# A change to a kernel

A Trainium2 kernel in raw Bass. Each change is traced through the code before it is run; then its result is given, and at the end why.

## The inputs

From the reference program:

~~~python
D_MODEL = 2048
BATCH = 1
SEQ = 256
DEPTH = 1
CHUNK = 64
N_META = 16
Q_BLOCK = 128
EPS = 1e-6
D_SSM = D_MODEL // 2
SSM_GROUP = 16
N_SSM_GROUPS = D_SSM // SSM_GROUP
SSM_STATE = 64
DT_MIN = 1e-3
DT_MAX = 1e-1
MLA_HEADS = 8
QK_NOPE = 128
QK_ROPE = 64
V_HEAD = 128
Q_LORA = 512
KV_LORA = 256
D_ATTN = MLA_HEADS * V_HEAD
ROPE_BASE = 10000.0
D_MIX = D_SSM + D_ATTN
D_IN = D_SSM + Q_LORA + KV_LORA + QK_ROPE
D_FF = 5504
CONV_W = 3
_first_inputs = first_inputs
_narrow_inputs = first_inputs
DEPTH_2 = 2
HEAD_DIM = 128
N_MIXERS = 4
HEADS_PER_MIXER = D_MODEL // HEAD_DIM // N_MIXERS
GROUP_WIDTH = HEADS_PER_MIXER * HEAD_DIM
MIX_WIDTH = N_MIXERS * GROUP_WIDTH
ROPE_THETA = 500000.0
ROPE_FRACTION = 4
NSA_KV_WIDTH = HEAD_DIM
NSA_CMP_BLOCK = 32
NSA_CMP_STRIDE = 16
NSA_CMP_HIDDEN = 256
NSA_SLC_BLOCK = 64
NSA_TOPK = 16
NSA_LOCAL_BLOCKS = 2
NSA_WINDOW = 512
DIFF_QK_DIM = HEAD_DIM // 2
D_FF_2 = 5632
CONV_WIDTH = 3
NEG_INF = -1e30
FORCE_SCORE = 1e9
def setup_inputs(seed=0):
    out = dict(first_inputs(seed))
    for name, value in second_inputs(seed + 1).items():
        if name != "x":
            out[name + "_2"] = value
    return out
def setup_inputs(seed=0):
    import zlib
    import numpy as np
    out = dict(_drawn_inputs(seed))
    spreads = {}
    factors = {'lam_re': 3.229,
     'norm_mix_pre_2': 8.0,
     'norm_mix_post_2': 8.0,
     'norm_mlp_pre_2': 8.0,
     'norm_mlp_post_2': 8.0,
     'nsa_pe_k_2': 8.0,
     'nsa_pe_v_2': 8.0,
     'nsa_cmp_k1_2': 8.0,
     'nsa_cmp_k2_2': 8.0,
     'nsa_cmp_v1_2': 8.0,
     'nsa_cmp_v2_2': 7.11,
     'fox_forget_bias_2': 8.0,
     'diff_lambda_2': 8.0,
     'diff_norm_2': 64.0,
     'mlp_conv_b_2': 28.234}
    for name, (base, spread) in spreads.items():
        noise = np.random.default_rng([zlib.crc32(name.encode()), seed]).standard_normal(out[name].shape)
        drawn = base * np.exp(spread * noise) if base else spread * noise
        out[name] = jnp.asarray(drawn.astype(out[name].dtype))
    for name, factor in factors.items():
        out[name] = (out[name] * factor).astype(out[name].dtype)
    return out
~~~

## The kernel

This version passes the check below. Parts that the changes do not touch are left out, as marked.

~~~python
import math
from contextlib import ExitStack
import concourse.bass as bass
import numpy as np
from concourse import mybir
F32 = mybir.dt.float32
F32R = mybir.dt.float32r
ALU = mybir.AluOpType
ACT = mybir.ActivationFunctionType
P = 128
D = 2048
DC = D // P
TILE = 2048
RAW = 4
# ... lines 15 to 47 left out
def mixer_plan():
    plan, uses, banks, slots = [], {}, 0, 0
    def put(kind, k, halves, wide=TILE):
# ... lines 51 to 65 left out
    for kind in "dcb":
        if kind == "c":
            for k in range(8):
                put("cmp", k, 1)
            use(1, *(("cmp", k) for k in range(4)))
            use(1, *(("cmp", k) for k in range(4, 8)))
# ... lines 72 to 85 left out
    for k in range(4):
        put("w2", k, 0)
        use(4, ("w2", k))
# ... lines 89 to 111 left out
    for kind, count, each in (("glu", TILES1["glu"], 0), ("w_out", TILES1["w_out"], 2)):
# ... lines 113 to 118 left out
        for kind, ks, wide in (("up", range(2 * at, 2 * (at + np_)), TILE), ("dn", range(DC * p, DC * (p + 1)), np_ * P)):
# ... lines 120 to 127 left out
N2 = len(PLAN2)
NM2 = PLAN2.index(("up", 0, TILE, None, None))
FIRST2 = (0, NM2)
# ... lines 131 to 154 left out
for _name, _n in (("ident", 128), ("ones", 128), ("rot_h", 128), ("rot_d", 128), ("cos_h", 256), ("sin_h", 256),
                  ("cos_d", 256), ("sin_d", 256), ("causal", 256), ("tri_ge", 128), ("tri_le", 256),
                  ("past", 384), ("past_neg", 384), ("cmp", 32), ("cmp01", 2 * 16)):
# ... lines 158 to 183 left out
R_WHI = R_RAW + RAW * TILE * 4
R_X = R_WHI + RAW * TILE * 4
# ... lines 186 to 194 left out
def build(nc, ins, outs, dbg=None, upto=None):
    ctx = ExitStack()
    with ctx:
        b = Builder(nc, ctx)
        assert R_S + 24000 < R_END, (R_S, R_END)
        sem = lambda n: ctx.enter_context(nc.semaphore(n))
        w_loaded = [sem(f"w_loaded{s}") for s in range(RAW)]
        w_hi = sem("w_hi")
        w_lo = sem("w_lo")
        w_used = sem("w_used")
        bank_free = sem("bank_free")
        stream_sems = [*w_loaded, w_hi, w_lo, w_used, bank_free]
        raw = b.at("raw", [P, RAW, TILE], R_RAW)
        whi = b.at("whi", [P, RAW, TILE], R_WHI, F32R)
        wlo = b.at("wlo", [P, RAW, TILE], R_RAW, F32R)
        eps = b.at("eps", [P, 1], R_END - 64)
        unused = b.at("unused", [P, 1], R_END - 32)
        G = [ctx.enter_context(nc.psum_tensor(f"gemm{s}", [P, 512], F32)) for s in range(RAW)]
        A = [ctx.enter_context(nc.psum_tensor(f"att{s}", [P, 512], F32)) for s in range(4)]
        stream = ins["stream"]
        class Phase:
# ... lines 216 to 226 left out
            def __exit__(self, *a):
                self.ctx.__exit__(*a)
                if a[0] is not None:
# ... lines 230 to 339 left out
        with Phase("front") as ph:
# ... lines 341 to 358 left out
            slot = lambda n: n % RAW
# ... lines 360 to 365 left out
            def _(sp):
                clear_old(sp)
                def load(n):
                    if n >= RAW:
                        sp.wait_ge(w_used, n - (RAW - 1))
# ... lines 371 to 392 left out
                for n in range(RAW, NB + RAW):
# ... lines 394 to 397 left out
                for n in range(NB + RAW, NB + 4 + RAW):
                    load(n)
                b.issued = NB + 4 + RAW
# ... lines 401 to 478 left out
            def _(pe):
# ... lines 480 to 563 left out
                def side(n):
                    c, odd = divmod(n - S0, 2)
                    if odd:
                        if 0 <= c < 8:
                            turn_v(c)
                        if 0 <= c - 1 < 8:
                            readout(c - 1)
                        if 0 <= c < 8:
                            feed(c)
                    else:
                        if 0 <= c - 2 < 8:
                            turn_y(c - 2)
                        if 0 <= c < 8:
                            taps(c)
                            turn_b(c)
                            shift(c)
                            turn_u(c)
                pe.wait_ge(c_in, 32)
                for n in range(2):
                    pe.wait_ge(w_lo, n + 1)
# ... lines 584 to 596 left out
                for n in range(2, 15):
                    pe.wait_ge(w_lo, n + 1)
# ... lines 599 to 608 left out
                    side(n)
                for i in range(3):
                    n = 15 + i
                    pe.wait_ge(w_lo, n + 1)
# ... lines 613 to 628 left out
                    side(n)
                pe.wait_ge(w_lo, 19)
# ... lines 631 to 652 left out
                side(18)
                pe.wait_ge(w_lo, 20)
# ... lines 655 to 667 left out
                side(19)
# ... lines 669 to 703 left out
                def glu(t, part):
                    n = NB + t
                    if part == 0:
                        pe.wait_ge(w_lo, n + 1)
# ... lines 708 to 721 left out
                for s in range(U + 3):
# ... lines 723 to 728 left out
                    if s in LATE:
                        side(20 + LATE.index(s))
# ... lines 731 to 733 left out
            def _(act):
                def hi(n):
                    act.wait_ge(w_loaded[slot(n)], 16 * (n // RAW + 1))
                    if n >= RAW:
                        act.wait_ge(w_used, n - (RAW - 1))
                    wide = TILE if n < NB else PLAN1[n - NB][2]
                    act.copy(whi[:, slot(n), 0:wide], raw[:, slot(n), 0:wide]).then_inc(w_hi, 1)
# ... lines 741 to 778 left out
                def side(n):
                    c, odd = divmod(n - S0, 2)
                    if odd:
                        if 0 <= c < 8:
                            keep_ub(c)
                        if 0 <= c - 1 < 8:
                            keep_vp(c - 1)
                    else:
                        if 0 <= c - 2 < 6:
                            finish(c - 2)
                        if 0 <= c < 8:
                            keep_b(c)
                            keep_t(c)
                            keep_v(c)
# ... lines 793 to 801 left out
                for c in range(DC):
# ... lines 803 to 806 left out
                    if c == 3:
                        hi(0)
# ... lines 809 to 811 left out
                    if c == 7:
                        hi(1)
                hi(2)
# ... lines 815 to 817 left out
                for n in range(NB):
                    if n >= 1:
                        hi(n + 2)
# ... lines 821 to 840 left out
                    side(n)
# ... lines 842 to 875 left out
                for s in range(U + 3):
# ... lines 877 to 880 left out
                    if s in LATE:
                        side(20 + LATE.index(s))
# ... lines 883 to 893 left out
                    if s in (5, 9, 18, 21):
                        hi(22 + (5, 9, 18, 21).index(s))
# ... lines 896 to 900 left out
            def _(dve):
# ... lines 902 to 906 left out
                def lo(n):
                    wide = TILE if n < NB else PLAN1[n - NB][2]
                    dve.wait_ge(w_hi, n + 1)
                    dve.tensor_tensor(wlo[:, slot(n), 0:wide], raw[:, slot(n), 0:wide], whi[:, slot(n), 0:wide].bitcast(F32),
                                      ALU.subtract).then_inc(w_lo, 1)
# ... lines 912 to 1016 left out
                def side(n):
                    c, odd = divmod(n - S0, 2)
                    if odd:
                        if 0 <= c < 8:
                            states(c)
                    else:
                        if 0 <= c < 8:
                            keep_taps(c)
                        if 0 <= c < 7:
                            b_powers(c + 1)
                        if c - 2 in (6, 7):
                            copy_y(c - 2)
# ... lines 1029 to 1044 left out
                for c in range(DC):
                    dve.wait_ge(x_high, c + 1)
                    low(xl[:, c, :], xT[:, c, :], gain("mix", c), xh[:, c, :]).then_inc(x_low, 1)
                    if c == 3:
                        lo(0)
                    if c == 7:
                        lo(1)
                    if c == 11:
                        factors()
                lo(2)
# ... lines 1055 to 1057 left out
                for n in range(15):
                    if n >= 1:
                        lo(n + 2)
# ... lines 1061 to 1072 left out
                    else:
                        side(n)
                    if n in LATE_AT:
                        rotations(dve, 1, tmp_late, late_part, late_to, LATE_SPANS, *LATE_AT[n])
                for i in range(3):
                    lo(17 + i)
# ... lines 1079 to 1095 left out
                    side(15 + i)
# ... lines 1097 to 1101 left out
                for i in range(5):
                    if i == 3:
                        side(18)
# ... lines 1105 to 1118 left out
                side(19)
# ... lines 1120 to 1161 left out
                for s in range(U + 4):
# ... lines 1163 to 1168 left out
                    if s in (9, 13, 16, 19, 22, 25):
                        lo(20 + (9, 13, 16, 19, 22, 25).index(s))
                    if s in LATE:
                        side(20 + LATE.index(s))
# ... lines 1173 to 1209 left out
        with Phase("back") as ph:
# ... lines 1211 to 1217 left out
            slot = lambda n: n % RAW
# ... lines 1219 to 1222 left out
            def _(sp):
                clear_old(sp)
                for n in range(b.issued, N1 + RAW):
                    if n == NB + 24 + RAW:
                        sp.dma_start(c2[:, :], ins["const2"][:, HEAD:NC2]).then_inc(c_loaded, 16)
                    if n == N1 - DC + 2 + RAW:
# ... lines 1229 to 1231 left out
                    sp.wait_ge(w_used, n - (RAW - 1))
                    sp.dma_start(raw[:, slot(n), 0:wide_of(n)], stream[n][:, 0:wide_of(n)]).then_inc(w_loaded[slot(n)], 16)
                b.issued = N1 + RAW
# ... lines 1235 to 1242 left out
            def _(pe):
# ... lines 1244 to 1262 left out
                for t in range(2):
                    pe.wait_ge(w_lo, NB + 5 + t)
# ... lines 1265 to 1279 left out
                for t in range(2, DC):
                    pe.wait_ge(w_lo, NB + 5 + t)
# ... lines 1282 to 1286 left out
                for n in range(NB + 20, N1):
                    kind, k, wide = PLAN1[n - NB]
                    use = USE1[kind, k]
                    if kind == "up":
                        pe.wait_ge(w_lo, n + 1)
# ... lines 1292 to 1307 left out
                    if c == 0:
                        for i in range(2):
                            pe.wait_ge(w_lo, n + i + 1)
# ... lines 1311 to 1318 left out
                    elif c >= 2:
                        pe.wait_ge(w_lo, n + 1)
# ... lines 1321 to 1337 left out
            def _(act):
                def hi(n):
                    act.wait_ge(w_loaded[slot(n)], 16 * (n // RAW + 1))
                    act.wait_ge(w_used, n - (RAW - 1))
                    act.copy(whi[:, slot(n), 0:wide_of(n)], raw[:, slot(n), 0:wide_of(n)]).then_inc(w_hi, 1)
# ... lines 1343 to 1361 left out
                for c in range(DC):
                    if c < 15 or True:
                        hi(NB + 6 + c)
# ... lines 1365 to 1371 left out
                for n in range(NB + 20, N1):
                    kind, k, wide = PLAN1[n - NB]
                    use = USE1[kind, k]
                    hi(n + 2)
# ... lines 1376 to 1392 left out
                    elif k // DC == last:
# ... lines 1394 to 1401 left out
            def _(dve):
                def lo(n):
                    dve.wait_ge(w_hi, n + 1)
                    dve.tensor_tensor(wlo[:, slot(n), 0:wide_of(n)], raw[:, slot(n), 0:wide_of(n)],
                                      whi[:, slot(n), 0:wide_of(n)].bitcast(F32), ALU.subtract).then_inc(w_lo, 1)
# ... lines 1407 to 1442 left out
                for c in range(DC):
                    lo(NB + 6 + c)
# ... lines 1445 to 1448 left out
                for n in range(NB + 20, N1):
                    kind, k, wide = PLAN1[n - NB]
                    use = USE1[kind, k]
                    if kind == "up":
                        j, odd = divmod(k, 2)
                        if k == 0:
                            lo(n + 2)
                            invert(rstd_f[:, :], 3)
                            dve.wait_ge(inverted, 3)
                        if odd:
# ... lines 1459 to 1463 left out
                            lo(n + 2)
# ... lines 1465 to 1469 left out
                        else:
# ... lines 1471 to 1478 left out
                            if k:
                                lo(n + 2)
# ... lines 1481 to 1488 left out
                    if p < last or c < DC - 2:
                        lo(n + 2)
# ... lines 1491 to 1503 left out
                    if p == last and c == DC - 2:
                        lo(n + 2)
# ... lines 1506 to 1509 left out
        cur.update(c=c2, map=C2)
# ... lines 1511 to 1569 left out
        def half_units():
# ... lines 1571 to 1583 left out
            for h in range(4):
                for i in range(2):
                    q = slice(i * P, (i + 1) * P)
                    nk = (i + 1) * P
                    units.append(dict(scores=[(q4a[:, h, q], kcmp[:, :], 0)], nk=CMPW, mask=cst("cmp", 32)[:, i * CMPW:(i + 1) * CMPW],
# ... lines 1589 to 1610 left out
        def layer(l):
# ... lines 1612 to 1615 left out
            for u in units:
                recips += 2 if u["factor"] is not None else 1
# ... lines 1618 to 1629 left out
            n0 = N1 + l * N2
            u0 = U1 + l * USES2
            n_all = N1 + LAYERS * N2
            with Phase(f"layer{l}") as ph:
                (swapped, by_cos, by_sin, added, padded, summed, high, low, gated, fx, fe, fl_, lm, hidden, hidden_t,
                 hidden_hi, hidden_lo, scored, masked, expd, inv, normed, turned, copied, valued, taken_hi, taken, squared,
                 rms_sum, d_rooted, chain, d_high, d_low, part_done, z_scored, z_abs, z_log, z_plus, z_cut, z_masked, z_sum, z_arg,
                 z_weigh, z_value, z_high, z_low, y_squared, y_summed, rooted, inverted, scaled, joined, x_high, x_low,
                 x_squared, x_summed, r_turned, u_copied, u_scaled, ident, conv, acted, hid_done, f_high, f_low, d_half,
                 halved, v_loaded, gathered, spread) = (ph.sem(k) for k in (
                     "swapped", "by_cos", "by_sin", "added", "padded", "summed", "high", "low", "gated", "fx", "fe", "fl", "lm",
                     "hidden", "hidden_t", "hidden_hi", "hidden_lo", "scored", "masked", "expd", "inv", "normed", "turned",
                     "copied", "valued", "taken_hi", "taken", "squared", "rms_sum", "d_rooted", "chain", "d_high", "d_low",
                     "part_done", "z_scored", "z_abs", "z_log", "z_plus", "z_cut", "z_masked", "z_sum", "z_arg", "z_weigh",
                     "z_value", "z_high", "z_low", "y_squared", "y_summed", "rooted", "inverted", "scaled", "joined", "x_high",
                     "x_low", "x_squared", "x_summed", "r_turned", "u_copied", "u_scaled", "ident", "conv", "acted", "hid_done",
                     "f_high", "f_low", "d_half", "halved", "v_loaded", "gathered", "spread"))
                slot = lambda n: (n0 + n) % RAW
                bank = lambda use: G[(u0 + use) % 4]
                wide_of = lambda n: PLAN2[n % N2][2]
                gain = lambda name, c: v2[:, V2[name] + c:V2[name] + c + 1]
                up_at = [sum(PASSES2[:p]) for p in range(len(PASSES2))]
                pass_of = lambda j: max(p for p in range(len(PASSES2)) if up_at[p] <= j)
                F2 = sum(PASSES2)
                @ph.block.sync
                def _(sp):
                    clear_old(sp)
                    for n in range(max(0, b.issued - n0), min(N2 + RAW, n_all - n0)):
                        if n == NM2 + 2 * F2 + 2 * DC + RAW:
# ... lines 1659 to 1665 stand in the diff
                @ph.block.gpsimd
                def _(pool):
                    def join(e):
                        for c in range(DC):
                            pool.wait_ge(scaled, DC * e + c + 1)
                            pool.tensor_tensor(X(c), X(c), scaled_y[:, c % 4, :], ALU.add).then_inc(joined, 1)
                    join(0)
                    pool.memset(kvc[:, :, T2:T1], 0.0)
                    pool.memset(tbh[:, :, 512:BW].bitcast(F32), 0.0)
                    pool.memset(tbl[:, :, 512:BW].bitcast(F32), 0.0)
                    pool.memset(hidh[:, :, :].bitcast(F32), 0.0)
                    pool.memset(hidl[:, :, :].bitcast(F32), 0.0).then_inc(padded, 1)
                    for c in range(14):
                        pool.wait_ge(bank_free, u0 + rope_after[c] + 1)
                        if c >= 2:
                            pool.wait_ge(added, c - 1)
                        pool.tensor_tensor(rope_a[:, c % 2, :], rope_in[c], cst(rope_of(c)[1], T2), ALU.mult).then_inc(by_cos, 1)
                    join(1)
                @ph.block.tensor
                def _(pe):
                    def sum_y(c, e):
                        pe.wait_ge(y_squared, DC * e + c + 1)
# ... lines 1688 to 1701 left out
                    def join(e):
                        n = FIRST2[e]
# ... lines 1704 to 1708 left out
                        for i in range(2):
                            if (e, i) != (0, 1):
                                pe.wait_ge(w_lo, n0 + n + i + 1)
                            pe.wait_ge(bank_free, u0 + use + i - 3)
                        for c in range(DC):
                            if (e, c) == (0, DC // 2):
                                pe.wait_ge(w_lo, n0 + n + 2)
# ... lines 1716 to 1801 left out
                    def side(z):
                        if z is None:
                            return
                        if z < 6:
                            turn_rope(z)
                        if z == 8:
                            pe.wait_ge(lm, 1)
                            pe.matmul(A[2][:, 0:2], cst("ones", 128), lamb[:, 0:2], start=True, stop=True).then_inc(lm, 1)
                        if Z_ROPE <= z < Z_ROPE + 8:
                            turn_rope(z - Z_ROPE + 6)
                        s = z - Z_UNIT
                        if 0 <= s < U:
                            scores(s)
                        if 2 <= s < U + 2:
                            turn(s - 2)
                        if 3 <= s < U + 3:
                            value(s - 3)
                        n = z - Z_NORM
                        if 1 <= n < 5:
                            pe.wait_ge(squared, n)
                            if n >= 3:
                                pe.wait_ge(d_rooted, n - 2)
                            pe.matmul(A[n % 2][:, 0:T2], cst("ones", 128), sqd[:, n - 1, :], start=True, stop=True).then_inc(rms_sum, 1)
                        q, odd = divmod(z - Z_STICK, 2)
                        if odd and 0 <= q < 6:
                            stick(q)
# ... lines 1828 to 1834 left out
                    for n, (kind, k, wide, mid, end) in enumerate(PLAN2):
                        if n in FIRST2:
                            join(FIRST2.index(n))
                        if n in FIRST2 or n - 1 in FIRST2:
                            continue
                        pe.wait_ge(w_lo, n0 + n + 1)
                        use = USE2[kind, k]
                        wh = lambda lo, cnt: whi[:, slot(n), lo:lo + cnt]
                        wl = lambda lo, cnt: wlo[:, slot(n), lo:lo + cnt]
                        if kind in "abcd":
                            pe.wait_ge(bank_free, u0 + use - 3)
                            for c in range(DC):
                                if c == 8:
                                    side(mid)
# ... lines 1849 to 1854 left out
                        elif kind in ("at", "bv", "cv", "dv"):
# ... lines 1856 to 1858 left out
                            for e in range(2):
                                if e == 1:
                                    side(mid)
# ... lines 1862 to 1868 left out
                        elif kind == "cmp":
# ... lines 1870 to 1875 left out
                                rows = slice((8 * q + j) * CMPW, (8 * q + j) * CMPW + P)
                                pe.matmul(bank(use)[:, 0:256], tbh[:, a, rows], wh(j * 256, 256), start=(q == 0 and j == 0), stop=False)
                                pe.matmul(bank(use)[:, 0:256], tbh[:, a, rows], wl(j * 256, 256), start=False, stop=False)
                                m = pe.matmul(bank(use)[:, 0:256], tbl[:, a, rows], wh(j * 256, 256), start=False, stop=(q == 3 and j == 7))
                            m.then_inc(w_used, 1)
                            if k == 4:
                                turn_hidden(0, USE2["turn", 0])
                        elif kind == "cmp2":
                            pe.wait_ge(bank_free, u0 + use - 3)
                            pe.wait_ge(hidden_lo, 2)
                            out = bank(use)[:, 0:CMPW]
                            for hc in range(2):
                                pe.matmul(out, wh(hc * 256, P), hidh[:, hc, 0:CMPW], start=(hc == 0), stop=False)
                                pe.matmul(out, wh(hc * 256, P), hidl[:, hc, 0:CMPW], start=False, stop=False)
                                pe.matmul(out, wl(hc * 256, P), hidh[:, hc, 0:CMPW], start=False, stop=(hc == 1))
                            out = bank(use)[:, 128:256]
                            for hc in range(2):
                                pe.matmul(out, hidh[:, 2 + hc, :], wh(hc * 256 + P, P), start=(hc == 0), stop=False)
                                pe.matmul(out, hidh[:, 2 + hc, :], wl(hc * 256 + P, P), start=False, stop=False)
                                m = pe.matmul(out, hidl[:, 2 + hc, :], wh(hc * 256 + P, P), start=False, stop=(hc == 1))
                            m.then_inc(w_used, 1)
                        elif kind == "w1":
# ... lines 1898 to 1905 stand in the diff
                            m.then_inc(w_used, 1)
                        elif kind == "w2":
                            if k == 0:
                                pe.wait_ge(z_low, 4)
                            for e in range(4):
                                pe.wait_ge(bank_free, u0 + use + e - 3)
                                for j in range(4):
                                    lo = (4 * e + j) * P
                                    pe.matmul(bank(use + e)[:, 0:T2], wh(lo, P), fh2[:, 4 + j, :], start=(j == 0), stop=False)
                                    pe.matmul(bank(use + e)[:, 0:T2], wh(lo, P), fl2[:, 4 + j, :], start=False, stop=False)
                                    m = pe.matmul(bank(use + e)[:, 0:T2], wl(lo, P), fh2[:, 4 + j, :], start=False, stop=(j == 3))
                                m.then_inc(part_done, 1)
                                if 4 * k + e >= 2:
                                    sum_y(4 * k + e - 2, 0)
                            pe.wait_ge(part_done, 4 * k + 4)
                            pe.sem_inc(w_used, 1)
                            if k == 3:
                                sum_y(DC - 2, 0)
                                sum_y(DC - 1, 0)
                        elif kind == "up":
                            pe.wait_ge(bank_free, u0 + use - 3)
                            for c in range(DC):
                                m = pair_step(use, n, c, c, DC, xp2)
                            m.then_inc(w_used, 1)
                        elif kind == "dn":
                            p, c = divmod(k, DC)
                            np_ = PASSES2[p]
                            if c == 0:
                                for i in range(2):
                                    pe.wait_ge(w_lo, n0 + n + i + 1)
# ... lines 1936 to 1943 left out
                            elif c >= 2:
# ... lines 1945 to 1960 left out
                        side(end)
# ... lines 1962 to 1964 left out
                def _(act):
                    def hi(n):
                        if n0 + n >= n_all:
                            return
                        wide = wide_of(n)
                        act.wait_ge(w_loaded[slot(n)], 16 * ((n0 + n) // RAW + 1))
                        act.wait_ge(w_used, n0 + n - (RAW - 1))
                        act.copy(whi[:, slot(n), 0:wide], raw[:, slot(n), 0:wide]).then_inc(w_hi, 1)
# ... lines 1973 to 2017 left out
                    def side(z):
                        if z is None:
                            return
                        if z == 4:
                            act.wait_ge(bank_free, u0 + USE2["at", 0] + 2)
                            act.activation(gates[:, :, :], tok[:, :, 256:268], ACT.Sigmoid).then_inc(gated, 1)
                        if z == 6:
                            act.preload_act_table_set("natural_log_exp_and_others")
                            act.wait_ge(fx, 2)
                            act.activation(flog[:, 1, :], flog[:, 1, :], ACT.Exp, scale=-1.0).then_inc(fe, 1)
                            act.wait_ge(fe, 1)
                            act.activation(flog[:, 1, :], flog[:, 1, :], ACT.Ln, bias=1.0).then_inc(fe, 1)
                        if z == 8:
                            act.wait_ge(lm, 2)
                            act.activation(lamb[:, 2:4], A[2][:, 0:2], ACT.Exp).then_inc(lm, 1)
                        s = z - Z_UNIT
                        if 2 <= s < U + 2:
                            copy_turned(s - 2)
                        if 0 <= s < U:
                            weigh(s)
                        if 3 <= s < U + 3:
                            take(s - 3)
                        n = z - Z_NORM
                        if 0 <= n < 4:
                            if n == 0:
                                act.wait_ge(taken, 8)
                                act.wait_ge(scored, U)
                            act.activation(sqd[:, n, :], od[:, n, :], ACT.Square).then_inc(squared, 1)
                        if 2 <= n < 6:
                            act.wait_ge(rms_sum, n - 1)
                            act.activation(sqd[:, n - 2, :], A[(n - 1) % 2][:, 0:T2], ACT.Sqrt, bias=eps[:, 0:1],
                                           scale=1.0 / 128).then_inc(d_rooted, 1)
                        if 3 <= n < 7:
                            act.wait_ge(chain, 2 * (n - 3) + 3)
                            act.activation(fh2[:, 12 + n - 3, :], odn[:, n - 3, :], ACT.Copy).then_inc(d_high, 1)
                        q, odd = divmod(z - Z_STICK, 2)
                        if odd and 0 <= q < 6:
                            stick(q)
# ... lines 2056 to 2065 left out
                    def join(e):
# ... lines 2067 to 2070 left out
                        hi(FIRST2[e] + 2)
                        pre = ("mix_pre", "mlp_pre")[e]
                        for c in range(DC):
                            if c == 12:
                                hi(FIRST2[e] + 3)
# ... lines 2076 to 2078 left out
                                act.wait_ge(x_summed, DC * e + c - 7)
                            act.activation(sq_x[:, c % 8, :], X(c), ACT.Square).then_inc(x_squared, 1)
                        root(rstd_x[:, :], A[1][:, 0:T2], x_summed, DC * e + DC)
                    def up(n, k):
                        j, odd = divmod(k, 2)
                        if odd:
                            act.wait_ge(conv, 2 * k)
                            act.activation(ac[:, j % 2, :], cg[:, j % 2, :], ACT.Gelu_apprx_tanh).then_inc(acted, 1)
                        elif j not in up_at:
                            high_f(j - 1)
                        act.wait_ge(w_used, n0 + n + 1)
                        if k >= 2:
                            act.wait_ge(conv, 2 * (k - 1))
                        act.activation(whole[:, k % 2, :], bank(USE2["up", k])[:, T2:2 * T2], ACT.Copy).then_inc(u_copied, 1)
                        act.wait_ge(u_scaled, k + 1)
                        if odd and j >= 2:
                            act.wait_ge(hid_done, j - 1)
                        dst = (cg, cv)[odd][:, j % 2, :]
                        col = j + F2 * odd
                        act.activation(dst, whole[:, k % 2, :], ACT.Identity, bias=gain("conv_b", col), scale=gain("conv2", col)).then_inc(ident, 1)
                        if odd and j + 1 in (*up_at, F2):
                            high_f(j)
                    def high_f(j):
                        act.wait_ge(hid_done, j + 1)
                        act.activation(fh2[:, j - up_at[pass_of(j)], :], hid[:, j % 2, :], ACT.Copy).then_inc(f_high, 1)
                    for n, (kind, k, wide, mid, end) in enumerate(PLAN2):
                        if n in FIRST2:
# ... lines 2106 to 2113 stand in the diff
                            p, c = divmod(k, DC)
                            if p == 0:
                                act.wait_ge(w_used, n0 + n + 1)
                                act.activation(y2[:, c, :], bank(USE2[kind, k])[:, T2:2 * T2], ACT.Copy).then_inc(d_half, 1)
                            if p == len(PASSES2) - 1:
                                if c == 0:
                                    act.activation(unused[:, :], eps[:, :], ACT.Sqrt)
                                square_y(c, 1, USE2[kind, k] + 1)
                        if kind == "w2":
                            if k == 0:
                                act.activation(unused[:, :], eps[:, :], ACT.Sqrt)
                            for e in range(4):
                                square_y(4 * k + e, 0, USE2[kind, k] + e + 1)
                        side(mid)
                        if kind == "cmp" and k in (3, 7):
                            a = k // 4
                            act.wait_ge(w_used, n0 + n + 1)
                            act.activation(hidg[:, a, :], bank(USE2["cmp", k])[0:CMPW, 0:256], ACT.Gelu_apprx_tanh).then_inc(hidden, 1)
                        side(end)
                @ph.block.vector
                def _(dve):
                    def lo(n):
                        if n0 + n >= n_all:
                            return
                        wide = wide_of(n)
                        dve.wait_ge(w_hi, n0 + n + 1)
                        dve.tensor_tensor(wlo[:, slot(n), 0:wide], raw[:, slot(n), 0:wide],
                                          whi[:, slot(n), 0:wide].bitcast(F32), ALU.subtract).then_inc(w_lo, 1)
                    def turn_rope(c):
                        dve.wait_ge(swapped, c + 1)
                        if c >= 2:
                            dve.wait_ge(added, c - 1)
                        dve.tensor_tensor(rope_b[:, c % 2, :], A[c % 2][:, 0:T2], cst(rope_of(c)[2], T2), ALU.mult).then_inc(by_sin, 1)
                        dve.wait_ge(by_sin, c + 1)
                        dve.wait_ge(by_cos, c + 1)
                        dve.tensor_tensor(rope_to[c], rope_a[:, c % 2, :], rope_b[:, c % 2, :], ALU.add).then_inc(added, 1)
                    def blocks(a):
                        if a == 0:
                            dve.wait_ge(padded, 1)
                            dve.wait_ge(bank_free, u0 + USE2["a", 5] + 1)
                        else:
                            dve.wait_ge(low, 1)
                        src = kvc[:, a, :]
                        windows = bass.AP(src.tensor, src.offset, [list(src.ap[0]), [1, 32], [16, CMPW]])
# ... lines 2158 to 2193 left out
                    def weigh(u):
# ... lines 2195 to 2198 left out
                        if x["factor"] is not None:
# ... lines 2200 to 2207 left out
                        dve.tensor_scalar(Pr[:, u % 3, 0:x["nk"]], Pr[:, u % 3, 0:x["nk"]], r, keep, ALU.mult,
                                          *([ALU.mult] if keep is not None else [])).then_inc(normed, 1)
# ... lines 2210 to 2250 left out
                    def side(z):
                        if z is None:
                            return
                        if z < 6:
                            turn_rope(z)
                        if z in (0, 2):
                            blocks(z // 2)
                        if z == 5:
                            forget()
                        if z == 9:
                            forget_end()
                        if Z_ROPE <= z < Z_ROPE + 8:
                            turn_rope(z - Z_ROPE + 6)
                        s = z - Z_UNIT
                        if 0 <= s < U:
                            mask(s)
                        if 1 <= s < U + 1:
                            weigh(s - 1)
                        if 3 <= s < U + 3:
                            take(s - 3)
                        n = z - Z_NORM
                        if 2 <= n < 6:
                            h = n - 2
                            dve.wait_ge(d_rooted, h + 1)
                            dve.reciprocal(sqd[:, h, :], sqd[:, h, :]).then_inc(chain, 1)
                            dve.wait_ge(chain, 2 * h + 2)
                            dve.scalar_tensor_tensor(out=odn[:, h, :], in0=od[:, h, :], scalar=lamb[:, 6:7], in1=sqd[:, h, :],
                                                     op0=ALU.mult, op1=ALU.mult).then_inc(chain, 1)
                        if 3 <= n < 7:
                            h = n - 3
                            dve.wait_ge(d_high, h + 1)
                            dve.tensor_tensor(fl2[:, 12 + h, :], odn[:, h, :], fh2[:, 12 + h, :].bitcast(F32), ALU.subtract).then_inc(d_low, 1)
                        q, odd = divmod(z - Z_STICK, 2)
                        if odd and 0 <= q < 6:
                            stick(q)
# ... lines 2286 to 2291 left out
                    def split_half(n, h):
                        at = slice(h * TILE // 2, (h + 1) * TILE // 2)
                        dve.wait_ge(w_hi, n0 + n + 1)
# ... lines 2295 to 2298 left out
                    def join(e):
# ... lines 2300 to 2302 left out
                        for c in range(DC):
                            if DC * e + c >= 4:
                                dve.wait_ge(joined, DC * e + c - 3)
                            dve.scalar_tensor_tensor(out=scaled_y[:, c % 4, :], in0=y2[:, c, :], scalar=gain(post, c), in1=A[2][:, 0:T2],
                                                     op0=ALU.mult, op1=ALU.mult).then_inc(scaled, 1)
                            if c == 4 and e == 0:
                                split_half(1, 1).then_inc(w_lo, 1)
                            if c == 12:
                                lo(FIRST2[e] + 2)
                            if c >= 2:
                                low_x(c - 2, e)
                        low_x(DC - 2, e)
                        low_x(DC - 1, e)
                        lo(FIRST2[e] + 3)
                        invert(rstd_x[:, :], 2 * e + 2)
                    def low_f(j):
                        dve.wait_ge(f_high, j + 1)
                        at = j - up_at[pass_of(j)]
                        dve.tensor_tensor(fl2[:, at, :], hid[:, j % 2, :], fh2[:, at, :].bitcast(F32), ALU.subtract).then_inc(f_low, 1)
                    def up(n, k):
                        j, odd = divmod(k, 2)
                        use = USE2["up", k]
# ... lines 2325 to 2330 stand in the diff
                        if k == 0:
                            dve.wait_ge(inverted, 4)
# ... lines 2333 to 2339 stand in the diff
                                                 op0=ALU.mult, op1=ALU.add).then_inc(conv, 1)
                        dve.wait_ge(conv, 2 * k + 1)
                        dve.scalar_tensor_tensor(out=dst[:, 2:T2], in0=u[:, 0:T2 - 2], scalar=gain("conv0", col), in1=dst[:, 2:T2],
                                                 op0=ALU.mult, op1=ALU.add).then_inc(conv, 1)
                        if odd:
                            dve.wait_ge(acted, j + 1)
                            dve.wait_ge(conv, 2 * k + 2)
                            dve.tensor_tensor(hid[:, j % 2, :], ac[:, j % 2, :], dst, ALU.mult).then_inc(hid_done, 1)
                            if j + 1 in (*up_at, F2):
                                low_f(j)
                    def down(n, k):
                        p, c = divmod(k, DC)
                        use = USE2["dn", k]
                        y = y2[:, c, :]
                        if p == 0:
                            dve.wait_ge(d_half, c + 1)
                            dve.tensor_tensor(y, bank(use)[:, 0:T2], y, ALU.add).then_inc(bank_free, 1)
                            return
                        dve.wait_ge(w_used, n0 + n + 1)
                        dve.tensor_tensor(y, y, bank(use)[:, 0:T2], ALU.add).then_inc(halved, 1)
                        dve.wait_ge(halved, DC * (p - 1) + c + 1)
                        dve.tensor_tensor(y, y, bank(use)[:, T2:2 * T2], ALU.add).then_inc(bank_free, 1)
# ... lines 2362 to 2366 left out
                    def evac(n, kind, k):
                        use = USE2[kind, k]
                        dve.wait_ge(w_used, n0 + n + 1)
                        out = bank(use)[:, 0:T2]
                        if kind == "a":
# ... lines 2372 to 2375 left out
                            elif k < 6:
# ... lines 2377 to 2380 left out
                        elif kind in ("b", "c", "d"):
# ... lines 2382 to 2389 left out
                        elif kind == "at" and k == 2:
# ... lines 2391 to 2393 left out
                        elif kind in ("bv", "cv", "dv") and k == 3:
# ... lines 2395 to 2398 left out
                                dve.tensor_scalar(v4[:, e, :], bank(use + e)[:, :], rstd_t[:, e:e + 1], None, ALU.mult).then_inc(bank_free, 1)
                        elif kind == "cmp2":
                            dve.tensor_copy(kcmp[:, :], bank(use)[:, 0:CMPW])
                            dve.tensor_copy(vcmp[:, :], bank(use)[0:CMPW, 128:256]).then_inc(bank_free, 1)
                        elif kind == "w1":
                            if k == 0:
                                dve.wait_ge(valued, U)
                                dve.wait_ge(d_high, 4)
                            dve.tensor_scalar(y2[:, k, :], out, 1.0, None, ALU.mult).then_inc(bank_free, 1)
                    def split_hidden(a):
                        turned_ = bank(USE2["turn", a])[:, 0:2 * CMPW].rearrange("p (e c) -> p e c", e=2)
                        dve.wait_ge(hidden_t, a + 1)
                        dve.tensor_scalar(hidh[:, 2 * a:2 * a + 2, 0:CMPW], turned_, 1.0, None, ALU.mult).then_inc(hidden_hi, 1)
                        dve.wait_ge(hidden_hi, a + 1)
                        dve.tensor_tensor(hidl[:, 2 * a:2 * a + 2, 0:CMPW], turned_, hidh[:, 2 * a:2 * a + 2, 0:CMPW].bitcast(F32),
                                          ALU.subtract).then_inc(hidden_lo, 1)
                        dve.wait_ge(hidden_lo, a + 1)
                        dve.sem_inc(bank_free, 1 + a)
                    for n, (kind, k, wide, mid, end) in enumerate(PLAN2):
                        if n in FIRST2:
                            join(FIRST2.index(n))
                        if kind == "up":
# ... lines 2421 to 2427 stand in the diff
                            if late and n < N2 - 1:
                                lo(n + 2)
                            elif late and n0 + N2 < n_all:
                                split_half(n + 2, 0)
                            continue
                        if n == 4:
                            dve.wait_ge(r_turned, 1)
                            dve.tensor_copy(rstd_t[:, :], A[3][:, 0:2]).then_inc(r_turned, 1)
                        side(mid)
                        if kind == "cmp" and k == 4:
                            split_hidden(0)
                        if (kind, k) == ("c", 0):
                            split_hidden(1)
                        if kind == "w2":
                            for e in range(4):
# ... lines 2443 to 2448 stand in the diff
                            dve.wait_ge(hidden_lo, 2)
                            dve.sem_inc(bank_free, 1)
                        side(end)
        for l in range(LAYERS):
            layer(l)
        with Phase("store") as ph:
            rooted, inverted, spread, scaled, joined, own_scaled, own_joined, stored = (ph.sem(k) for k in (
                "rooted", "inverted", "spread", "scaled", "joined", "own_scaled", "own_joined", "stored"))
            own = [c for c in range(DC) if c % 3 == 2]
            given = [c for c in range(DC) if c % 3 != 2]
            slot_of = lambda k: G[k // 2 % 4][:, k % 2 * T2:k % 2 * T2 + T2]
            @ph.block.scalar
            def _(act):
                act.activation(root_t, A[0][:, 0:2], ACT.Sqrt, bias=eps[:, 0:1], scale=1.0 / D).then_inc(rooted, 1)
            @ph.block.tensor
            def _(pe):
                pe.wait_ge(inverted, 1)
                for i in range(2):
                    m = pe.matmul(A[2][:, i * P:i * P + P], root_t[:, i:i + 1].to_broadcast([P, P]), cst("ident", P), start=True, stop=True)
                m.then_inc(spread, 1)
            @ph.block.vector
            def _(dve):
# ... lines 2471 to 2517 left out
def lay_out(x):
# ... lines 2519 to 2533 left out
    for l in range(LAYERS):
# ... lines 2535 to 2556 left out
        assert len(t) == N2
# ... lines 2558 to 2646 left out
_SHAPES = dict(stream=(N1 + LAYERS * N2, P, TILE), hT=(P, DC * T1), vec1=(P, NV1), s5=(P, 96 + 2560),
# ... lines 2648 to 2663 left out
~~~

## The check

Each version is built for the chip and then run in the instruction-level simulator with its race detector on. The run must end, and the outputs must be finite and agree with the reference within bounds. A version can fail by a data race, a semaphore race, a deadlock, NaN or inf, wrong values, a read of memory that it has not written, or a refusal by the build. The simulator fills memory that was never written with NaN and refuses most reads of bytes that still belong to an earlier tile.

## Change 1, to the kernel above

~~~diff
--- before.py
+++ after.py
@@ -1659,7 +1659,7 @@
                             sp.wait_ge(conv, 4 * F2)
                             sp.dma_start(v2[:, :], ins["vec2"][l + 1]).then_inc(v_loaded, 16)
                         wide = wide_of(n)
-                        sp.wait_ge(w_used, n0 + n - (RAW - 1))
+                        sp.wait_ge(w_lo, n0 + n - (RAW - 1))
                         sp.dma_start(raw[:, slot(n), 0:wide], stream[n0 + n][:, 0:wide]).then_inc(w_loaded[slot(n)], 16)
                     b.issued = min(n0 + N2 + RAW, n_all)
                     sp.wait_ge(v_loaded, 16)
@@ -1898,8 +1898,9 @@
                             pe.wait_ge(bank_free, u0 + use - 3)
                             if k == 0:
                                 pe.wait_ge(taken, groups)
-                                pe.wait_ge(d_low, 4)
                             for j, c in enumerate(W1_CHUNKS):
+                                if k == 0 and c >= 12:
+                                    pe.wait_ge(d_low, c - 11)
                                 pe.matmul(bank(use)[:, 0:T2], wh(j * P, P), fh2[:, c, :], start=(j == 0), stop=False)
                                 pe.matmul(bank(use)[:, 0:T2], wh(j * P, P), fl2[:, c, :], start=False, stop=False)
                                 m = pe.matmul(bank(use)[:, 0:T2], wl(j * P, P), fh2[:, c, :], start=False, stop=(j == 11))
@@ -2106,8 +2107,9 @@
                             join(FIRST2.index(n))
                             if kind == "up":
                                 act.activation(unused[:, :], eps[:, :], ACT.Gelu_apprx_tanh)
-                        if n not in FIRST2 and n - 1 not in FIRST2:
-                            hi(n + 2)
+                            hi(n + 4)
+                        elif n - 1 not in FIRST2 and n + 1 not in (FIRST2[1], N2):
+                            hi(n + 3)
                         if kind == "up":
                             up(n, k)
                         if kind == "dn":
@@ -2325,6 +2327,8 @@
                         u = whole[:, k % 2, :]
                         dst = (cg, cv)[odd][:, j % 2, :]
                         col = j + F2 * odd
+                        if k == 1:
+                            lo(n + 3)
                         dve.wait_ge(u_copied, k + 1)
                         dve.tensor_tensor(u, bank(use)[:, 0:T2], u, ALU.add).then_inc(bank_free, 1)
                         dve.wait_ge(bank_free, u0 + use + 1)
@@ -2333,7 +2337,7 @@
                         dve.tensor_tensor(u, u, rstd_x[:, :], ALU.mult).then_inc(u_scaled, 1)
                         if not odd and j not in up_at:
                             low_f(j - 1)
-                        if n not in FIRST2 and n - 1 not in FIRST2:
+                        if k > 2:
                             lo(n + 2)
                         dve.wait_ge(ident, k + 1)
                         dve.scalar_tensor_tensor(out=dst[:, 1:T2], in0=u[:, 0:T2 - 1], scalar=gain("conv1", col), in1=dst[:, 1:T2],
@@ -2421,7 +2425,8 @@
                             up(n, k)
                             continue
                         late = kind == "dn" and k >= len(PASSES2) * DC - 2
-                        if n not in FIRST2 and n - 1 not in FIRST2 and not late:
+                        inside = kind == "w2" and k < 3
+                        if n not in FIRST2 and n - 1 not in FIRST2 and not late and not inside:
                             lo(n + 2)
                         if kind == "dn":
                             down(n, k)
@@ -2443,6 +2448,8 @@
                                 c = 4 * k + e
                                 dve.wait_ge(part_done, c + 1)
                                 dve.tensor_tensor(y2[:, c, :], y2[:, c, :], bank(USE2[kind, k] + e)[:, 0:T2], ALU.add).then_inc(bank_free, 1)
+                                if inside and e == 1:
+                                    lo(n + 2)
                         else:
                             evac(n, kind, k)
                         if (kind, k) == ("c", 0):
~~~

### Trace

1. The hunks in order.
- H1, `sync` in `layer`: the gate on the load of tile n into `raw[:, slot(n)]` changes from `w_used` to `w_lo`, with the same threshold `n0 + n - (RAW - 1)`.
- H2, PE `w1`: one `d_low >= 4` before the chunk loop becomes `d_low >= c - 11` for c >= 12 when k == 0. It touches `fh2`, `fl2` and `d_low`.
- H3, ACT main loop: `hi(n + 2)` becomes `hi(n + 4)` at a join tile and `hi(n + 3)` elsewhere, with n - 1 in FIRST2 and n + 1 in (FIRST2[1], N2) excluded. It touches `whi` and `w_hi`.
- H4, DVE `up`: `lo(n + 3)` is added at k == 1. It touches `wlo` and `w_lo`.
- H5, DVE `up`: `lo(n + 2)` now runs only for k > 2.
- H6, DVE main loop: `inside` leaves out the early `lo(n + 2)` for `w2` with k < 3.
- H7, DVE `w2`: that `lo(n + 2)` comes after the add of e == 1.

2. H1, the bytes. `raw = b.at("raw", [P, RAW, TILE], R_RAW)` and `wlo = b.at("wlo", [P, RAW, TILE], R_RAW, F32R)` have the same base and shape. Slot s of `raw` is slot s of `wlo`. `lo(n)` subtracts in place: it reads `raw[:, slot(n)]`, writes `wlo[:, slot(n)]` and increments `w_lo`. The slot must then hold the low part until the PE has read it.

3. H1, the counts. `w_lo` reaches g + 1 when `lo` of global tile g has finished, and `w_used` reaches g + 1 when the PE has finished with tile g. The load of global tile g + 4 goes into slot g % 4. The old wait was `w_used >= g + 1`, so tile g was consumed. The new wait is `w_lo >= g + 1`, so the low part of tile g has only been written. It covers the DVE write, and also the ACT read of `raw`, because `lo` waits for `w_hi`. Is the PE read covered? The PE's own wait for tile g is `pe.wait_ge(w_lo, n0 + n + 1)`, which is the same value. SP and PE are released by the same increment.

4. H1, first trip. Layer 0 has n0 = N1, and the phase "back" leaves `b.issued = N1 + RAW`, so SP starts at n = 4 with `w_lo >= n0 + 1`. In slot terms, tile 4 goes to the slot of tile 0. `join(0)` on the PE waits for the same `w_lo >= n0 + 1` for i = 0 before it uses tile 0. Nothing in SP's printed loop waits for a PE event before this DMA starts, while tile 0's low part sits in the destination.

5. H1, a middle trip. Take `w2` at k = 1, tile n. The PE waits for `w_lo >= n0 + n + 1`, then runs e = 0..3 with `wl(lo, P)` over columns 0 to 2047, and only then raises `w_used`. Each e also waits for `bank_free` from the DVE. SP passes `w_lo >= n0 + n + 1` for tile n + 4 well before that, because `lo(n)` runs about two tiles ahead. The DMA writes `raw[:, slot(n), 0:wide]`, the very bytes that `wlo[:, slot(n), ...]` gives the PE.

6. H1, does another wait order them? `act.wait_ge(w_used, n0 + n - (RAW - 1))` in `hi` holds the ACT copy, not the DMA, and it comes after `w_loaded`. Could the in-order SP queue help through an earlier entry? Each earlier load waits only for a smaller `w_lo`; the single `conv` wait for `v2` occurs once and late in the layer. By the Trainium skill's big-picture page, engines run in parallel and synchronize only through semaphores, so the PE read and the DMA write stay unordered. On the last trips of a layer, the `dn` tiles follow the same pattern. The suspicion stands: a DMA write races with a PE read.

7. H2. ACT writes `fh2[:, 12 + h, :]`. DVE then waits for `d_high >= h + 1` and writes `fl2[:, 12 + h, :]` with `d_low`. For c = 12 + h the new threshold is h + 1, which covers both tensors. For c < 12 the `taken` wait remains. The order of `W1_CHUNKS` is left out, but each chunk of 12 or more has its own threshold, so any order is covered.

8. H3, the sequence of `hi`. Join 0 issues 2 and 3, then n = 0 issues 4, n = 1 nothing, n = 2 issues 5. With F = NM2, n = F - 3 issues F, n = F - 2 issues F + 1, n = F - 1 is excluded, and join 1 issues F + 2 and F + 3. Tile F then issues F + 4 and F + 2 issues F + 5. At the end N2 - 2 issues N2 + 1 and N2 - 1 is excluded, for the next join. No tile is skipped or repeated. Does a `whi` slot get overwritten early? `hi(n + 3)` waits for `w_used >= n0 + n`, meaning tile n - 1 is consumed, which has that slot. `hi(F + 4)` waits for tile F to be used; the PE finishes it inside the join from `lo` tiles already made. No cycle appears in the printed lines.

9. H4 and H5. At k == 1, n = F + 1, so `lo(F + 4)` waits for `w_hi >= n0 + F + 5`, which ACT issued at tile F before `up(n, 0)`. At k = 2 nothing is issued; k = 3 gives `lo(F + 5)`, and ACT issues `hi(F + 5)` at F + 2. The order is unbroken, assuming `up` tiles 0 to 3 are adjacent in the plan, as the initial pass suggests; its widths are left out.

10. H6 and H7. For `w2` with k = 0..2, exactly one `lo(n + 2)` remains, after e == 1. The PE needs `part_done` for e = 0, 1 of tile n, which depends on `w_lo` of tile n only, issued two tiles before. No deadlock. The `hi(n + 2)` it needs was issued by ACT at n - 1 or earlier, so ACT cannot hold it behind tile n.

11. Weighing. The schedule hunks H2 to H7 keep their counts. H1 lets the DMA refill a slot whose low part the PE has still to read, from tile 4 of layer 0 onward, on every tile. The missing order does not depend on timing, so the race detector should meet it at the start of layer 0. Wrong sums would follow from the same fault, as a later consequence. No hang is indicated before that. The forecast is a data race between the stream DMA into `raw` and the PE read of `wlo`.

Verdict before the run: it fails with a data race (chance of passing: 2 in 100).

### Result

The version failed with a data race.

~~~text
RaceCondition: Single-core race (core 0)
READ(wlo_3_51) without proper synchronization with prior op WRITE(raw_1_49) that updates w_loaded2 to 720, but this READ only waited on w_loaded2 >= 704. The prior op is SDMA packets on HWDGE queue of SP (qSPDynamicHW) engines 0,1,2,3,4,5,6,7,8,9,10,11,12,13,14,15 (#193 on engine 0).
Prior Instruction I-13041 :  SP DMACopy wait:S[w_lo]>=175 out=[dt.float32@raw_1_49_set+4096:[[8192, 128], [1, 2048]]] in=[dt.float32@in_stream_dram_set+46661632:[[2048, 128], [1, 2048]]] queue=qSPDynamicHW mode=Copy oob_is_err=True cce_op=AluOpType.bypass single_packet=False ant_dge_precooked=True  update:S[w_loaded2]+=16
Current Instruction I-13589 :  PE Matmult out=[dt.float32@gemm3_set:[[512, 128], [1, 256]]] in=[dt.float32r@x_pair2_90_12955_set:[[8192, 128], [1, 256]], dt.float32r@wlo_3_51_set+4096:[[8192, 128], [1, 128]]] start_tensor_calc=False stop_tensor_calc=False tile_size=(128, 128) tile_position=(0, 0) 
~~~

## Trying a fix

Steps 3 to 6 found it: offset 4096 is slot 2; 720 is tile 178's load, gated by `w_lo >= 175`. The PE still reads tile 174's low part, covered by 704. The repair must supply `w_used >= 175`, PE consumption of tile 174, before that DMA.

~~~diff
--- before.py
+++ after.py
@@ -1660,5 +1660,5 @@
                             sp.dma_start(v2[:, :], ins["vec2"][l + 1]).then_inc(v_loaded, 16)
                         wide = wide_of(n)
-                        sp.wait_ge(w_lo, n0 + n - (RAW - 1))
+                        sp.wait_ge(w_used, n0 + n - (RAW - 1))
                         sp.dma_start(raw[:, slot(n), 0:wide], stream[n0 + n][:, 0:wide]).then_inc(w_loaded[slot(n)], 16)
                     b.issued = min(n0 + N2 + RAW, n_all)
~~~

With `w_used`, a refill starts only after the PE has finished with the tile in that slot, so the race closes. The other hunks stay. Their `hi(n + 3)` now meets the later load, but it already waits for the same `w_used` count, so no cycle is visible. The remaining risk is a left-out side step that ACT reaches only behind the earlier `hi`, which would deadlock; that is unlikely. Chance of passing: 90 in 100.

The patched version passed the check.

The pass confirms that refilling a slot only after the PE has used its tile ends the race; the patched version was not run on a chip. It cures the fault by taking H1 back whole, giving up only the load's earlier start beside the PE's reads. The printed stream loads in "front" (from tile `RAW` on) and "back" already wait for `w_used`. The deadlock feared over left-out side steps did not appear. No hunk from H2 to H7 was tested alone.

## Why change 1 failed

A buffer may be refilled only after its last reader, and the reader of the low part in `wlo` is the PE, not the DVE that writes it in place. The original `w_used` wait counted the PE's own increments after its reads, and so protected the slot. The Trainium skill's architecture page calls unsynchronised access to the same memory a real hazard, so on a chip the matmul could read new stream data as the low part.

The trace in hindsight. The forecast was right. Steps 2 and 3 decided it: the shared base of `raw` and `wlo`, and `w_lo` marking a write instead of a read. Step 4's first case fits the message: a wait of n0 + 1 = 175 gives n0 = 174, likely the first load of layer 0, though the value of `N1` is not printed.

Step 10 is false in "which depends on `w_lo` of tile n only". `part_done` for e = 0, 1 also needs `pe.wait_ge(bank_free, u0 + use + e - 3)`, at k = 0 `z_low` >= 4, and in later tiles the `y_squared` wait inside `sum_y`. Its "The PE needs `part_done`" is misleading for these adds: the PE raises the count, and the DVE waits for it before each add. Step 6 is false in "Each earlier load waits only for a smaller `w_lo`": the loads of the phase "back" wait for `w_used`, though at most for `N1`, which does not cover the first tile of layer 0.

The first run stopped at the race and left the schedule untested. The patched version keeps H2 to H7 and ran to the end, so the conclusions of steps 8 and 10 that nothing deadlocks held in that run. The order in step 9, which assumed adjacent `up` tiles, agrees with the pass, though the plan's widths stay unprinted.

To carry over. When a buffer reload's wait moves to another semaphore, check which views overlap the buffer's bytes, and whether the awaited count comes after the last access through each of them, directly or through a chain of waits. A count that an in-place writer raises does not cover a later reader.
